# A change to a kernel

A Trainium2 kernel in raw Bass. Each change is traced through the code before it is run; then its result is given, and at the end why.

## The inputs

From the reference program:

~~~python
D_MODEL = 1024
BATCH = 1
SEQ = 256
DEPTH = 2
GRID_W = 64
CTX_LEN = 256
N_MIXERS = 3
EXPAND = 2
D_INNER = EXPAND * D_MODEL
NORM_EPS = 1e-6
RWKV_HEAD = 64
RWKV_HEADS = D_INNER // RWKV_HEAD
RWKV_DECAY_LORA = 64
RWKV_ICLR_LORA = 64
RWKV_VRES_LORA = 32
RWKV_N_MU = 6
RWKV_GN_EPS = 64e-5
HYENA_EMB = 33
HYENA_FILTER_WIDTH = 64
HYENA_SIN_W = 1.0
HYENA_FAST_DECAY = 0.3
HYENA_SLOW_DECAY = 1.5
HYENA_TARGET = 1e-2
HGRN_KEY = 128
HGRN_HEADS = D_INNER // HGRN_KEY
HGRN_VAL = D_INNER // HGRN_HEADS
HGRN_CHUNK = 32
D_MIX = D_MODEL
CHUNK = 128
A_GROUPS = 4
A_WIDTH = D_MIX // 4
A_HEAD = A_WIDTH // A_GROUPS
B_GROUPS = 4
B_WIDTH = D_MIX // 4
CONV_W = 3
C_HEADS = 4
C_WIDTH = D_MIX // 2
C_HEAD = C_WIDTH // C_HEADS
ROPE_BASE = 10000.0
D_PROJ = 2 * A_WIDTH + 3 * B_WIDTH + 4 * C_WIDTH
D_FF = 2816
MACARON = 0.5
EPS = 1e-6
_drawn_inputs = setup_inputs
def setup_inputs(seed=0):
    out = dict(first_inputs(seed))
    for name, value in second_inputs(seed + 1).items():
        if name != "x":
            out[name + "_2"] = value
    return out
def setup_inputs(seed=0):
    import zlib
    import numpy as np
    out = dict(_drawn_inputs(seed))
    spreads = {}
    factors = {'l0_a0': 3.077, 'l0_ln_b': 6.067}
    for name, (base, spread) in spreads.items():
        noise = np.random.default_rng([zlib.crc32(name.encode()), seed]).standard_normal(out[name].shape)
        drawn = base * np.exp(spread * noise) if base else spread * noise
        out[name] = jnp.asarray(drawn.astype(out[name].dtype))
    for name, factor in factors.items():
        out[name] = (out[name] * factor).astype(out[name].dtype)
    return out
~~~

## The kernel

This version passes the check below. Parts that the changes do not touch are left out, as marked.

~~~python
from contextlib import ExitStack
import numpy as np
import concourse.bass as bass
from concourse import mybir
ALU = mybir.AluOpType
# ... lines 6 to 11 stand in the diff
S = 256
NT = S // P
E = 2 * D
ET = E // P
HEAD = 64
LORA = 64
FF = 2816
FT = FF // P
WIDE = 512
EPS = 1e-6
GN_EPS = 64e-5
CH = 64
AW = 256
CW = 512
CHEADS = 4
PROJ = 2 * AW + 3 * AW + 4 * CW
EMB, HW = 33, 64
SLOTS = 4
SMALL = 16 * 14
class Phase:
    def __init__(self, nc, pool):
        self.nc, self.pool, self.used = nc, pool, {}
        self.stack = ExitStack()
    def __enter__(self):
        self.block = self.stack.enter_context(self.nc.Block())
        return self
    def __getitem__(self, name):
        if name not in self.used:
            self.used[name] = self.pool[len(self.used)]
        return self.used[name]
    def __exit__(self, *exc):
        self.stack.__exit__(*exc)
        if exc[0] is None:
            if self.used:
                self.nc.sync.sem_clear(range(self.pool[0].num, self.pool[len(self.used) - 1].num + 1))
            self.nc.all_engine_barrier()
        return False
class Ring:
    def __init__(self, ph, buf):
        self.ph, self.buf, self.pieces = ph, buf, []
        self.counts = [0] * SLOTS
    def load(self, sp, parts, free):
        i = len(self.pieces)
        slot = i % SLOTS
        if i >= SLOTS:
            sp.wait_ge(*free)
        for dst, src in parts(self.buf[:, slot, :]):
            sp.dma_start(dst, src).then_inc(self.ph[f"panel_landed_{slot}"], 16)
            self.counts[slot] += 16
        self.pieces.append(self.counts[slot])
    def wait(self, pe, i):
        pe.wait_ge(self.ph[f"panel_landed_{i % SLOTS}"], self.pieces[i])
        return self.buf[:, i % SLOTS, :]
def chan(v):
    return v.rearrange("(k p) -> p k", p=P)
class Program:
    def __init__(self, nc, ctx, a, out):
        self.nc, self.a, self.out, self.n = nc, a, out, 0
        def sb(name, *shape):
            return ctx.enter_context(nc.sbuf_tensor(name, [P, *shape], F32))
        self.sems = [ctx.enter_context(nc.semaphore(f"s{i}")) for i in range(90)]
        self.psum = ctx.enter_context(nc.psum_tensor("psum", [P, 8, WIDE], F32))
        self.ring = sb("ring", SLOTS, KT * WIDE)
        self.x = sb("x", NT, D)
        self.xn = sb("xn", NT, D)
        self.hT = sb("hT", KT, 2 * S)
# ... lines 78 to 82 left out
        self.gain = sb("gain", KT)
        self.cond = sb("cond", KT, 2)
        self.shift, self.scale = sb("shift", 2, KT), sb("scale", 2, KT)
        self.post = sb("post", D)
# ... lines 87 to 89 left out
    def scratch(self, ctx):
        def sb(*shape):
            self.n += 1
            return ctx.enter_context(self.nc.sbuf_tensor(f"scratch{self.n}", [P, *shape], F32))
        return sb
    def load_start(self):
        nc = self.nc
        with self.phase() as ph:
# ... lines 98 to 108 left out
            def _(act):
# ... lines 110 to 113 left out
                act.activation(self.cond[:, :, :], self.cond[:, :, :], ACT.Silu).then_inc(ph["cond_ready"], 1)
    def norm_dve_stats(self, ph, dve, x, n=NT):
        for t in range(n):
            dve.tensor_tensor_reduce(out=self.xn[:, t, :], in0=x[:, t, :], in1=x[:, t, :], scale=1.0, scalar=0.0,
                                     op0=ALU.mult, op1=ALU.add, accum_out=self.ss[:, t:t + 1]).then_inc(ph["squares"], 1)
        dve.wait_ge(ph["squares"], n)
        dve.tensor_scalar(self.ms[:, 0:n], self.ss[:, 0:n], 1.0 / D, EPS, ALU.mult, ALU.add).then_inc(ph["mean_square"], 1)
    def norm_pool(self, ph, pool, n=NT):
        pool.wait_ge(ph["mean_square"], 1)
        pool.tensor_tensor(self.rstd[:, 0:n], self.ms[:, 0:n], self.half[:, 0:n], ALU.pow).then_inc(ph["rstd_ready"], 1)
    def norm_dve_scale(self, ph, dve, x, n=NT):
# ... lines 125 to 127 left out
    def norm_pe(self, ph, pe, bank=4):
        pe.wait_ge(ph["xn_ready"], NT)
        for k in range(KT):
# ... lines 131 to 133 left out
            mm.then_inc(ph["turned"], 1)
    def norm_act(self, ph, act, scale, bias=None, bank=4, at=0):
        for k in range(KT):
            if k // 2 % 2 == 0:
                act.wait_ge(ph["turned"], (k // 2 + 1) * 2)
                act.activation(self.hT[:, k, at:at + S], self.psum[:, bank + k // 2, k % 2 * S:(k % 2 + 1) * S], ACT.Identity,
                               scale=scale[:, k:k + 1], bias=bias[:, k:k + 1] if bias is not None else 0.0).then_inc(ph["h_even"], 1)
    def norm_dve_turn(self, ph, dve, scale, bias=None, bank=4, at=0):
        for k in range(KT):
            if k // 2 % 2 == 1:
                dve.wait_ge(ph["turned"], (k // 2 + 1) * 2)
                src = self.psum[:, bank + k // 2, k % 2 * S:(k % 2 + 1) * S]
                if bias is None:
                    ins = dve.tensor_scalar(self.hT[:, k, at:at + S], src, scale[:, k:k + 1], None, ALU.mult)
                else:
                    ins = dve.tensor_scalar(self.hT[:, k, at:at + S], src, scale[:, k:k + 1], bias[:, k:k + 1], ALU.mult, ALU.add)
                ins.then_inc(ph["h_odd"], 1)
    def norm_wait(self, ph, eng):
        eng.wait_ge(ph["h_even"], KT // 2)
        eng.wait_ge(ph["h_odd"], KT // 2)
    def mixer(self, l):
        a, psum, hT, ident = self.a, self.psum, self.hT, self.ident
        kp = "a (k p) n -> p (a k) n"
        order = [1280, 1792, 2304, 2816, 0, 512, 1024]
        width = [WIDE] * 6 + [AW]
        with ExitStack() as ctx:
            sb = self.scratch(ctx)
# ... lines 161 to 170 left out
            v, sg = sb(NT, CW), sb(NT, CW)
# ... lines 172 to 179 left out
            with self.phase() as ph:
                ring = Ring(ph, self.ring)
                @ph.block.sync
                def _(sp):
                    for i, (c, w) in enumerate(zip(order, width)):
                        def parts(slot):
                            yield (slot.rearrange("p (k n) -> p k n", n=WIDE)[:, :, 0:w],
                                   a["w_in_2"][bass.ds(l, 1)].rearrange(kp, p=P)[:, :, c:c + w])
                        ring.load(sp, parts, (ph["proj_ready"], [2, 4, 6, 8][i - SLOTS] if i >= SLOTS else 0))
                    for i in range(2):
                        def parts(slot):
                            yield (slot.rearrange("p (k n) -> p k n", n=D),
                                   a["w_out_2"][bass.ds(l, 1)].rearrange(kp, p=P)[:, 4 * i:4 * i + 4, :])
                        ring.load(sp, parts, (ph["proj_ready"], [8, 12][i]))
                @ph.block.scalar
                def _(act):
                    with self.nc.allow_non_contiguous_dma(reason="small vectors"):
                        act.dma_start(self.gain[:, :], a["mix_norm_2"][bass.ds(l, 1)].rearrange("a (k p) -> p (a k)", p=P)).then_inc(ph["gain_in"], 16)
# ... lines 198 to 212 left out
                    self.norm_act(ph, act, self.gain)
                    for t in range(NT):
                        act.wait_ge(ph["proj_ready"], 5 + t)
                        act.activation(v[:, t, :], psum[:, t, :], ACT.Copy).then_inc(ph["v_ready"], 1)
                    for t in range(NT):
                        act.wait_ge(ph["proj_ready"], 7 + t)
                        act.activation(sg[:, t, :], psum[:, 2 + t, :], ACT.Silu).then_inc(ph["gate_ready"], 1)
# ... lines 220 to 223 left out
                    for i in range(3):
                        act.wait_ge(ph["proj_ready"], 11 + i)
                        act.activation(bcx[:, 2 * i:2 * i + 2, :], psum[:, [2, 3, 0][i], :].rearrange("p (c s) -> p c s", c=2), ACT.Copy).then_inc(ph["bcx_ready"], 1)
                @ph.block.gpsimd
                def _(pool):
# ... lines 229 to 231 left out
                    for n, (var_in, out_sem, cnt) in enumerate(((ph["var_a"], ph["rs_a"], 8), (ph["var_c"], ph["rs_c"], 8))):
# ... lines 233 to 235 left out
                def _(dve):
# ... lines 237 to 239 left out
                    self.norm_dve_turn(ph, dve, self.gain)
# ... lines 241 to 272 left out
                    for j in range(8):
                        dve.tensor_scalar(vg[:, j, :], vg[:, j, :], mv[:, j, 0:1], rs[:, j:j + 1], ALU.subtract, ALU.mult).then_inc(ph["va_scaled"], 1)
# ... lines 275 to 306 left out
                    for j in range(8):
                        dve.tensor_scalar(ret[:, j // 4, (j % 4) * P:(j % 4 + 1) * P], rg[j], mv[:, 8 + j, 0:1], rs[:, 8 + j:9 + j],
                                          ALU.subtract, ALU.mult).then_inc(ph["ret_scaled"], 1)
                    dve.wait_ge(ph["gate_ready"], 2)
                    for t in range(NT):
# ... lines 312 to 314 left out
                        dve.tensor_tensor(ret[:, t, :], ret[:, t, :], sg[:, t, :], ALU.mult).then_inc(ph["ret_gated"], 1)
# ... lines 316 to 318 left out
                    for t in range(NT):
                        for n in range(2):
                            dve.wait_ge(ph["out_ready"], 2 * t + n + 1)
                            xs = self.x[:, t, n * WIDE:(n + 1) * WIDE]
                            dve.tensor_tensor(xs, psum[:, 2 * t + n, :], xs, ALU.add).then_inc(ph["x_ready"], 1)
                @ph.block.tensor
                def _(pe):
                    self.norm_pe(ph, pe)
                    self.norm_wait(ph, pe)
                    def panel(i):
                        return ring.wait(pe, i).rearrange("p (k n) -> p k n", n=WIDE)
                    def by_token(i, bank, c0=0, n=WIDE, at=0, one=False):
                        w = panel(i)
                        for t in range(NT):
                            dst = psum[:, bank, at + t * n:at + (t + 1) * n] if one else psum[:, bank + t, :]
                            for k in range(KT):
                                mm = pe.matmul(dst, hT[:, k, t * P:(t + 1) * P], w[:, k, c0:c0 + n], start=(k == 0), stop=(k == KT - 1))
                            if not one or t == NT - 1:
                                mm.then_inc(ph["proj_ready"], 1)
                    def by_channel(i, bank, c0):
                        w = panel(i)
                        for c in range(2):
                            for k in range(KT):
                                mm = pe.matmul(psum[:, bank, c * S:(c + 1) * S], w[:, k, c0 + c * P:c0 + (c + 1) * P], hT[:, k, 0:S],
# ... lines 343 to 389 left out
                    for t in range(NT):
                        for h in range(CHEADS):
                            hs = slice(h * P, (h + 1) * P)
                            mm = pe.matmul(psum[:, 2 + t, hs], pT[:, t, h, :], v[:, t, hs], start=True, stop=(t == 0))
                            if t:
                                mm = pe.matmul(psum[:, 2 + t, hs], qx[:, h, :], kv[:, hs], start=False, stop=True)
                        mm.then_inc(ph["ret_ready"], 1)
                    for t in range(NT):
                        pe.wait_ge(ph["ret_gated"], t + 1)
                        for h in range(CHEADS):
                            mm = pe.transpose(psum[:, 4 + t, h * P:(h + 1) * P], ret[:, t, h * P:(h + 1) * P], ident[:, :])
                        mm.then_inc(ph["yc_turned"], 1)
                    pe.wait_ge(ph["bcx_ready"], 3)
                    pe.wait_ge(ph["va_ready"], 1)
                    pe.wait_ge(ph["ya_ready"], 1)
                    pe.wait_ge(ph["yb_ready"], 1)
                    pe.wait_ge(ph["yc_ready"], 2)
                    w = [ring.wait(pe, 7 + i).rearrange("p (k n) -> p k n", n=D) for i in range(2)]
                    for t in range(NT):
                        for n in range(2):
                            for k in range(KT):
                                mm = pe.matmul(psum[:, 2 * t + n, :], yT[:, k, t * P:(t + 1) * P], w[k // 4][:, k % 4, n * WIDE:(n + 1) * WIDE],
                                               start=(k == 0), stop=(k == KT - 1))
                            mm.then_inc(ph["out_ready"], 1)
    def group_stats(self, ph, dve, groups, bn, mv, var, at, done):
        n = len(groups)
        for j, g in enumerate(groups):
            dve.bn_stats(bn[:, at + j, :], g).then_inc(ph[f"stats_{at}"], 1)
        for j in range(n):
            dve.wait_ge(ph[f"stats_{at}"], j + 1)
            dve.bn_aggr(mv[:, at + j, :], bn[:, at + j, :]).then_inc(ph[f"aggregated_{at}"], 1)
        dve.wait_ge(ph[f"aggregated_{at}"], n)
        dve.tensor_scalar(var[:, at:at + n], mv[:, at:at + n, 1], EPS, None, ALU.add).then_inc(done, 1)
    def finish(self, normed=True):
        x, a = self.x, self.a
        with ExitStack() as ctx:
            gain = ctx.enter_context(self.nc.sbuf_tensor([P, D], F32))
            with self.phase() as ph:
                @ph.block.sync
                def _(sp):
                    if normed:
                        sp.dma_start(gain[:, :], a["final_norm_2"].partition_broadcast(P)).then_inc(ph["gain_in"], 16)
                    for t in range(NT):
                        if normed:
                            sp.wait_ge(ph["y_ready"], t + 1)
                        sp.dma_start(self.out[0, t * P:(t + 1) * P, :], (self.xn if normed else x)[:, t, :]).then_inc(ph["stored"], 16)
                    sp.wait_ge(ph["stored"], 16 * NT)
                if not normed:
                    return
                @ph.block.gpsimd
                def _(pool):
                    self.norm_pool(ph, pool)
                @ph.block.vector
                def _(dve):
                    self.norm_dve_stats(ph, dve, x)
                    dve.wait_ge(ph["rstd_ready"], 1)
                    dve.wait_ge(ph["gain_in"], 16)
                    for t in range(NT):
# ... lines 448 to 463 stand in the diff
                        def parts(slot):
# ... lines 465 to 501 stand in the diff
                            dve.scalar_tensor_tensor(out=self.x[:, t, n * WIDE:(n + 1) * WIDE], in0=psum[:, 4 + 2 * t + n, :],
                                                     scalar=0.5, in1=self.x[:, t, n * WIDE:(n + 1) * WIDE],
                                                     op0=ALU.mult, op1=ALU.add).then_inc(ph["x_ready"], 1)
# ... lines 505 to 536 stand in the diff
            sb = self.scratch(ctx)
            tiles = [sb(P) for _ in range((total + P - 1) // P)]
            with self.phase() as ph:
                @ph.block.sync
                def _(sp):
                    at = n = 0
                    for r in rows:
                        done = 0
                        while done < r.shape[0]:
                            k = min(r.shape[0] - done, P - at % P)
                            sp.dma_start(tiles[at // P][at % P:at % P + k, :], r[done:done + k, :]).then_inc(ph["rows_in"], 16)
                            done, at, n = done + k, at + k, n + 1
                    self.row_loads = n
                @ph.block.tensor
                def _(pe):
                    pe.wait_ge(ph["rows_in"], 16 * self.row_loads)
                    for i, tile in enumerate(tiles):
                        n = min(P, total - i * P)
                        pe.transpose(self.psum[:, i, 0:n], tile[0:n, :], self.ident[0:n, 0:n]).then_inc(ph["rows_turned"], 1)
                @ph.block.vector
                def _(dve):
                    for i in range(len(tiles)):
                        n = min(P, total - i * P)
                        dve.wait_ge(ph["rows_turned"], i + 1)
                        dve.tensor_copy(cols[:, i * P:i * P + n], self.psum[:, i, 0:n]).then_inc(ph["cols_ready"], 1)
    def adaln(self, l, conds):
        a, psum = self.a, self.psum
        with ExitStack() as ctx:
            sb = self.scratch(ctx)
            bias, ada = sb(3 * D), sb(3 * D)
            panels = 3 * D // WIDE
            with self.phase() as ph:
                ring = Ring(ph, self.ring)
                @ph.block.sync
                def _(sp):
                    for j in range(panels):
                        def parts(slot):
                            yield (slot.rearrange("p (k n) -> p k n", n=WIDE),
                                   a["ada_w"][l].rearrange("(k p) n -> p k n", p=P)[:, :, j * WIDE:(j + 1) * WIDE])
                        ring.load(sp, parts, (ph["ada_ready"], j - SLOTS + 1))
                @ph.block.scalar
                def _(act):
                    act.dma_start(bias[0:2, :], a["ada_b"][l].partition_broadcast(2)).then_inc(ph["bias_in"], 16)
                    act.dma_start(self.post[:, :], a["norm_post"][l].partition_broadcast(P)).then_inc(ph["post_in"], 16)
                    with self.nc.allow_non_contiguous_dma(reason="a gain vector"):
                        act.dma_start(self.gain[:, :], chan(a["norm_pre"][l])).then_inc(ph["gain_in"], 16)
                @ph.block.tensor
                def _(pe):
                    for j in range(panels):
                        w = ring.wait(pe, j).rearrange("p (k n) -> p k n", n=WIDE)
                        for k in range(KT):
                            mm = pe.matmul(psum[0:2, j, :], self.cond[:, k, :], w[:, k, :], start=(k == 0), stop=(k == KT - 1))
                        mm.then_inc(ph["ada_ready"], 1)
                    pe.wait_ge(ph["biased"], panels)
                    for k in range(2 * KT):
                        mm = pe.transpose(psum[:, 6, 2 * k:2 * k + 2], ada[0:2, k * P:(k + 1) * P], self.ident[0:2, 0:2])
                    mm.then_inc(ph["ada_turned"], 1)
                    for n in range(2):
                        mm = pe.matmul(psum[:, n, :], self.ones[0:1, :], ada[0:1, 2 * D + n * WIDE:2 * D + (n + 1) * WIDE], start=True, stop=True)
                    mm.then_inc(ph["gate_spread"], 1)
                @ph.block.vector
                def _(dve):
                    dve.wait_ge(ph["bias_in"], 16)
                    for j in range(panels):
                        dve.wait_ge(ph["ada_ready"], j + 1)
                        dve.tensor_tensor(ada[0:2, j * WIDE:(j + 1) * WIDE], psum[0:2, j, :], bias[0:2, j * WIDE:(j + 1) * WIDE], ALU.add).then_inc(ph["biased"], 1)
# ... lines 603 to 605 left out
                    for c in range(conds):
                        dve.tensor_copy(self.shift[:, c, :], cols[:, c, 0:KT]).then_inc(ph["shift_ready"], 1)
                        dve.scalar_tensor_tensor(out=self.scale[:, c, :], in0=cols[:, c, KT:2 * KT], scalar=1.0, in1=self.gain[:, :],
# ... lines 609 to 611 left out
                    for n in range(2):
                        s = slice(n * WIDE, (n + 1) * WIDE)
                        dve.tensor_tensor(self.post[:, s], self.post[:, s], psum[:, n, :], ALU.mult).then_inc(ph["post_ready"], 1)
    def norm_first(self, x, c, at):
        with self.phase() as ph:
            @ph.block.vector
            def _(dve):
                self.norm_dve_stats(ph, dve, x)
                self.norm_dve_scale(ph, dve, x)
                self.norm_dve_turn(ph, dve, self.scale[:, c, :], self.shift[:, c, :], at=at)
# ... lines 622 to 628 left out
            def _(act):
                self.norm_act(ph, act, self.scale[:, c, :], self.shift[:, c, :], at=at)
    def out_first(self, l, uT):
        a, psum = self.a, self.psum
        with self.phase() as ph:
            ring = Ring(ph, self.ring)
            @ph.block.sync
            def _(sp):
                for q in range(ET // 4):
                    def parts(slot):
                        yield (slot.rearrange("p (k n) -> p k n", n=D),
                               a["w_out"][l].rearrange("(k p) n -> p k n", p=P)[:, 4 * q:4 * q + 4, :])
                    ring.load(sp, parts, None)
            @ph.block.tensor
            def _(pe):
                for q in range(ET // 4):
                    w = ring.wait(pe, q).rearrange("p (k n) -> p k n", n=D)
                    for i in range(4):
                        e = 4 * q + i
                        for t in range(NT):
                            for n in range(2):
                                mm = pe.matmul(psum[:, 2 * t + n, :], uT[:, e, t * P:(t + 1) * P], w[:, i, n * WIDE:(n + 1) * WIDE],
# ... lines 651 to 657 left out
            def _(dve):
                o = self.hT[:, :, :].rearrange("p k s -> p (k s)")[:, 0:NT * D].rearrange("p (t d) -> p t d", t=NT)
                for t in range(NT):
                    for n in range(2):
                        dve.wait_ge(ph["out_ready"], 2 * t + n + 1)
                        dve.tensor_copy(o[:, t, n * WIDE:(n + 1) * WIDE], psum[:, 2 * t + n, :]).then_inc(ph["out_copied"], 1)
# ... lines 664 to 672 left out
    def rwkv_mixes(self, mix, lora, cols):
        a, psum, hT = self.a, self.psum, self.hT
        groups = [(0, "r", S), (1, "k", 2 * S), (2, "v", 2 * S), (3, "g", S), (4, "w", 2 * S), (5, "a", 2 * S)]
        with ExitStack() as ctx:
            sb = self.scratch(ctx)
# ... lines 678 to 680 left out
            wl = self.ring[:, 0, 0:KT * 256].rearrange("p (k n) -> p k n", n=256)
            with self.phase() as ph:
# ... lines 683 to 686 left out
                def _(dve):
                    n = 0
                    def diff(dst, other, own):
                        nonlocal n
                        dve.tensor_tensor(dst, other, own, ALU.subtract).then_inc(ph["shifted"], 1)
# ... lines 692 to 696 left out
                    for q in range(4):
                        for k in (2 * q, 2 * q + 1):
                            h, d = hT[:, k, 0:S], xx[:, k, 0:S]
# ... lines 700 to 712 left out
                    for k in range(KT):
                        h, d = hT[:, k, S:2 * S], xx[:, k, S:2 * S]
# ... lines 715 to 721 left out
                    for g, name, w in groups[4:] + groups[:4]:
# ... lines 723 to 725 left out
                        for k in range(KT):
                            dve.scalar_tensor_tensor(out=dst[:, k, 0:w], in0=xx[:, k, 0:w], scalar=cols[:, g * KT + k:g * KT + k + 1],
                                                     in1=hT[:, k, 0:w], op0=ALU.mult, op1=ALU.add).then_inc(ph["mixed"], 1)
# ... lines 729 to 742 left out
    def rwkv_room(self, sb):
        C, XC, BD = self.C, self.XC, self.BD
        room = [self.ring[:, 2:SLOTS, :].rearrange("p s n -> p (s n)"), self.x[:, :, :].rearrange("p t d -> p (t d)")]
        left = [2 * KT * WIDE, NT * D]
        at = [0, 0]
        def carve(*shape):
            n = int(np.prod(shape))
            q = 0 if at[0] + n <= left[0] else 1
            if at[q] + n > left[q]:
                return sb(*shape)[(slice(None),) * (1 + len(shape))]
            v = room[q][:, at[q]:at[q] + n]
            at[q] += n
            names = "abc"[:len(shape)]
            if len(shape) > 1:
                v = v.rearrange(f"p ({' '.join(names)}) -> p {' '.join(names)}", **{c: n for c, n in zip(names, shape)})
# ... lines 758 to 761 left out
        r.w = self.ring[:, 1, :].rearrange("p (k j n) -> p k j n", j=4, n=P)
        bk = self.ring[:, 0, :].rearrange("p (q c n) -> p q c n", q=4, n=BD)
        r.btok, r.ktok = [bk[:, z] for z in range(2)], [bk[:, 2 + z] for z in range(2)]
        r.U = [self.hT[:, 2 * z:2 * z + 2, :].rearrange("p k (c n) -> p (k c) n", n=BD) for z in range(2)]
        r.T = [self.hT[:, 4 + 2 * z:6 + 2 * z, :].rearrange("p k (c n) -> p (k c) n", n=BD) for z in range(2)]
# ... lines 767 to 781 left out
        r.cur, r.ln, r.D = sb(10), sb(2), sb(2, C)
# ... lines 783 to 787 left out
    def rwkv_step(self, r, head, tail, mix, lora, prm, uT):
        a, psum, ident = self.a, self.psum, self.ident
# ... lines 790 to 793 left out
        heads = (slice(0, CH), slice(CH, P))
# ... lines 795 to 806 left out
        with self.phase() as ph:
# ... lines 808 to 825 left out
            def _(pe):
                def project():
# ... lines 828 to 836 left out
                    def rank(what, z, b):
                        zs = slice(LORA * z, LORA * z + LORA)
# ... lines 839 to 956 left out
                if doing_tail:
                    for z in range(2):
# ... lines 959 to 964 left out
                        for q, src in enumerate((r.bbd[z], r.kbd[z])):
# ... lines 966 to 990 left out
            def _(act):
                def take():
                    act.wait_ge(ph["proj_ready"], 1)
                    act.activation(r.K, psum[:, 4, :], ACT.Copy).then_inc(ph["k_ready"], 1)
# ... lines 995 to 1002 left out
                    act.activation(r.Rr, psum[:, 5, 0:S], ACT.Copy).then_inc(ph["r_ready"], 1)
                    act.activation(r.G, psum[:, 5, S:2 * S], ACT.Copy).then_inc(ph["graw_ready"], 1)
# ... lines 1005 to 1017 left out
                if doing_head:
                    for j in range(4):
                        act.wait_ge(ph["b_turned"], j + 1)
                        act.activation(four(r.B[j // 2], j % 2), bank(j), ACT.Copy).then_inc(ph["b_ready"], 1)
                    for m in range(LEVELS):
                        for j in range(4):
# ... lines 1024 to 1027 left out
                            act.activation(four(r.T[z], half), bank((4 if m == 0 else 0) + j), ACT.Copy).then_inc(ph["t_level"], 1)
                    for n in range(C):
                        for z in range(2):
# ... lines 1031 to 1034 left out
                            act.activation(r.Rs[z], psum[:, z, 0:BD], ACT.Copy).then_inc(ph[f"rhs_{z}"], 1)
                        for z in range(2):
                            c = order[z][n]
                            if 0 < n < C - 1:
                                act.activation(r.DS[z], r.St[z], ACT.Copy, scale=r.D[:, z, c:c + 1]).then_inc(ph[f"ds_{z}"], 1)
# ... lines 1040 to 1043 left out
                if doing_tail:
                    act.wait_ge(ph["proj_ready"], 4)
                    act.wait_ge(ph["zeroed"], 1)
                    for h in range(2):
                        act.activation(r.vbd[heads[h], :, h * CH:(h + 1) * CH], chunks(psum[heads[h], 6, :]), ACT.Copy).then_inc(ph["v_ready"], 1)
                    if doing_head:
                        act.wait_ge(ph["bonus_read"], 1)
                    act.activation(r.V, psum[:, 6, 0:S], ACT.Copy).then_inc(ph["v_ready"], 1)
                    for z in range(2):
                        act.wait_ge(ph["l_ready"], 2 * z + 2)
                        act.activation(r.E3[z], r.L[z], ACT.Exp, scale=DECAY).then_inc(ph["e_ready"], 1)
                        act.wait_ge(ph["lex_ready"], z + 1)
                        act.activation(r.E1[z], r.L[z], ACT.Exp, scale=-DECAY).then_inc(ph["e_ready"], 1)
                        act.activation(r.E2[z], r.E2[z], ACT.Exp, scale=-DECAY).then_inc(ph["e_ready"], 1)
                    for q in range(2):
                        act.wait_ge(ph["v_turned"], q + 1)
                        act.activation(four(r.Vt, q), bank(4 + q), ACT.Copy).then_inc(ph["vt_ready"], 1)
# ... lines 1061 to 1063 left out
                if doing_tail:
                    for z in range(2):
                        for q in range(4):
                            act.wait_ge(ph["tok_turned"], 4 * z + q + 1)
                            act.activation(four((r.btok, r.ktok)[q // 2][z], q % 2), bank((4, 5, 7, 2)[q]), ACT.Copy).then_inc(ph["tok_ready"], 1)
            @ph.block.gpsimd
            def _(pool):
# ... lines 1071 to 1085 left out
                for z in range(2):
                    pool.wait_ge(ph["l_ready"], 2 * z + 2)
                    pool.tensor_tensor(r.E2[z], r.L[z], r.sig[z], ALU.subtract).then_inc(ph["lex_ready"], 1)
                    pool.wait_ge(ph["kd_scaled"], z + 1)
                    pool.tensor_tensor(r.kd[z], r.kd[z], r.K, ALU.mult).then_inc(ph["kd_ready"], 1)
                for z in range(2):
# ... lines 1092 to 1102 left out
                    for h in range(2):
                        hs, cs = heads[h], slice(h * CH, (h + 1) * CH)
# ... lines 1105 to 1119 left out
            def _(dve):
# ... lines 1121 to 1149 left out
                if doing_head:
# ... lines 1151 to 1173 left out
                    for n in range(C):
# ... lines 1175 to 1181 left out
                        for z in range(2):
# ... lines 1183 to 1188 left out
                            if n == 0:
                                dve.tensor_scalar(r.St[z], psum[:, z, 2 * BD:3 * BD], r.D[:, z, c:c + 1], None, ALU.mult).then_inc(ph[f"state_{z}"], 1)
                            else:
                                dve.wait_ge(ph[f"ds_{z}"], n)
                                dve.scalar_tensor_tensor(out=r.St[z], in0=psum[:, z, 2 * BD:3 * BD], scalar=r.D[:, z, c:c + 1], in1=r.DS[z],
# ... lines 1194 to 1207 left out
                if doing_head:
                    dve.wait_ge(ph["mean_made"], 1)
                    dve.wait_ge(ph["y_ready"], 2)
                    dve.tensor_tensor(r.yn, r.y, psum[:, 0, 0:S], ALU.subtract).then_inc(ph["centred"], 1)
                    dve.wait_ge(ph["centred"], 1)
                    dve.tensor_tensor(r.y, r.yn, r.yn, ALU.mult).then_inc(ph["squared"], 1)
                if doing_tail:
                    dve.wait_ge(ph["kk_ready"], 1)
                    dve.wait_ge(ph["zeroed"], 2 if doing_head else 8)
                    for z in range(2):
                        dve.wait_ge(ph["e_ready"], 3 * z + 3)
                        for h in range(2):
                            hs, cs = heads[h], slice(h * CH, (h + 1) * CH)
# ... lines 1221 to 1224 left out
                        dve.tensor_copy(r.D[:, z, :], chunks(r.E1[z])[:, :, CH - 1 if z == 0 else 0]).then_inc(ph["ar_laid"], 1)
# ... lines 1226 to 1261 left out
    def rwkv_layer(self):
# ... lines 1263 to 1265 left out
        with ExitStack() as ctx:
            u_dram = self.nc.dram_tensor("u_scratch", [P, ET, S], F32, kind="Internal").ap()
            with ExitStack() as inner:
                sb = self.scratch(inner)
# ... lines 1270 to 1272 left out
                def rows(name):
                    v = a[name]
                    if len(v.shape) == 2:
# ... lines 1276 to 1279 left out
                with ExitStack() as early:
                    ctx_x = self.scratch(early)(NT, D)
                    with self.phase() as ph:
                        @ph.block.sync
                        def _(sp):
                            sp.dma_start(ctx_x[:, :, :], a["ctx"][0].rearrange("(t p) d -> p t d", p=P)).then_inc(ph["ctx_in"], 16)
# ... lines 1286 to 1289 left out
                with ExitStack() as cst:
                    sb = self.scratch(cst)
# ... lines 1292 to 1310 left out
            uT = self.scratch(ctx)(ET, S)
# ... lines 1312 to 1318 left out
    def hyena_hidden(self, hdn):
        a, psum = self.a, self.psum
# ... lines 1321 to 1323 left out
        with ExitStack() as ctx:
            sb = self.scratch(ctx)
            z, w1, w23 = sb(S), sb(W), sb(2, W)
            b, turns = sb(4), sb(S)
            with self.phase() as ph:
                @ph.block.sync
                def _(sp):
                    sp.dma_start(z[0:EMB, :], a["k_pos"]).then_inc(ph["hidden_in"], 16)
                    sp.dma_start(w1[0:EMB, :], a["l1_f_w1"]).then_inc(ph["hidden_in"], 16)
                    for j, name in enumerate(("l1_f_w2", "l1_f_w3")):
                        sp.dma_start(w23[0:W, j, :], a[name]).then_inc(ph["hidden_in"], 16)
                    with self.nc.allow_non_contiguous_dma(reason="64-element vectors"):
                        for j, name in enumerate(("l1_f_b1", "l1_f_b2", "l1_f_b3", "l1_sin_freq")):
# ... lines 1337 to 1367 left out
    def hyena_tiles(self, i, U, hdn, prm, dft, idft, uT):
        a, psum, hT, ident = self.a, self.psum, self.hT, self.ident
        with ExitStack() as ctx:
            sb = self.scratch(ctx)
# ... lines 1372 to 1379 left out
            w = self.ring[:, :, :].rearrange("p s (k j n) -> p s k j n", j=4, n=P)
            COL = (2, 1, 0, 3)
            assert U <= SLOTS
            with self.phase() as ph:
# ... lines 1384 to 1396 left out
                def _(pe):
                    def piece(u, j):
# ... lines 1399 to 1404 left out
                        for k in range(KT):
                            mm = pe.matmul(psum[:, bank, (j % 2) * S:(j % 2 + 1) * S], w[:, u, k, j, :], hT[:, k, 0:S], start=(k == 0), stop=(k == KT - 1))
# ... lines 1407 to 1448 left out
                def _(act):
                    def load(u):
                        if u >= U:
                            return
                        b, d = 2 * (u % 2), u % 2
                        act.wait_ge(ph["edges"], 2)
                        act.wait_ge(ph["proj_ready"], 4 * u + 2)
                        if u >= 2:
                            act.wait_ge(ph["tile_done"], u - 1)
                        act.activation(pad[d][:, 0:2, 1:S + 1], psum[:, b, :].rearrange("p (j s) -> p j s", j=2), ACT.Copy).then_inc(ph["copied"], 1)
                        act.wait_ge(ph["proj_ready"], 4 * u + 4)
                        act.activation(pad[d][:, 2, 1:S + 1], psum[:, b + 1, 0:S], ACT.Copy).then_inc(ph["copied"], 1)
                        act.activation(gate[d][:, :], psum[:, b + 1, S:2 * S], ACT.Silu).then_inc(ph["copied"], 1)
                    load(0)
                    for u in range(U):
                        act.wait_ge(ph["ut_made"], u + 1)
                        act.activation(ut[u % 2][:, :, :], psum[:, 5, 0:S].rearrange("p (t n) -> p t n", t=NT), ACT.Copy).then_inc(ph["ut_ready"], 1)
# ... lines 1466 to 1468 left out
                        act.activation(AB[:, :, :], psum[:, 6, :].rearrange("p (q s) -> p q s", q=2), ACT.Copy).then_inc(ph["ab_ready"], 1)
# ... lines 1470 to 1472 left out
                        act.activation(Yf[:, :, :], psum[:, 4, :].rearrange("p (q n) -> p q n", q=4), ACT.Copy).then_inc(ph["yf_ready"], 1)
                        load(u + 1)
# ... lines 1475 to 1479 left out
                def _(dve):
# ... lines 1481 to 1483 left out
                    for u in range(U):
# ... lines 1485 to 1493 left out
                        dve.tensor_tensor(fdif[:, :, :], hw[:, :, 1, :], hw[:, :, 0, :], ALU.subtract).then_inc(ph["fdif_ready"], 1)
# ... lines 1495 to 1519 left out
                        dve.tensor_tensor(Y[:, 1, :], m2[:, 0, :], m1[:, 1, :], ALU.subtract).then_inc(ph["spectrum_ready"], 1)
# ... lines 1521 to 1531 left out
    def hyena_layer(self):
# ... lines 1533 to 1536 left out
        with ExitStack() as ctx:
            sb = self.scratch(ctx)
            uT = sb(ET, S)
            with ExitStack() as inner:
                sb = self.scratch(inner)
                prm, hdn = sb(13 * ET), sb(S)
                dft, idft = sb(NT, 2 * S), sb(4, S)
                def rows(name):
                    v = a[name]
                    if len(v.shape) == 2:
# ... lines 1547 to 1560 left out
def build(nc, a, out, parts=("first", "second")):
    with ExitStack() as ctx:
        prog = Program(nc, ctx, a, out)
        prog.load_start()
        if "rwkv" in parts or "first" in parts:
            prog.rwkv_layer()
        if "hyena" in parts or "first" in parts:
            prog.hyena_layer()
        if "second" in parts or "ffn" in parts or "mixer" in parts:
            with nc.Fori(0, 2 if "second" in parts else 1) as l:
                if "mixer" not in parts:
                    prog.ffn(l, "ffn1_norm_2", "ffn1_w_gate_2", "ffn1_w_up_2", "ffn1_w_down_2")
                if "ffn" not in parts:
                    prog.mixer(l)
                if "second" in parts:
                    prog.ffn(l, "ffn2_norm_2", "ffn2_w_gate_2", "ffn2_w_up_2", "ffn2_w_down_2")
        prog.finish("second" in parts)
# ... lines 1578 to 1593 left out
    before = np.stack([j[:, None] < j[None, :], j[:, None] > j[None, :]])
# ... lines 1595 to 1624 left out
_INS = ["x", "c", "ctx", "c_ctx", "ada_w", "ada_b", "norm_pre", "norm_post", "w_out",
# ... lines 1626 to 1630 left out
def kernel(**inputs):
# ... lines 1632 to 1636 left out
    for name, v in {**given, **constants()}.items():
        arrays[f"in_{name}"] = v
        a[name] = nc.dram_tensor(f"in_{name}", v.shape, mybir.dt.from_np(v.dtype), kind="ExternalInput").ap()
    out = nc.dram_tensor("out_0", (1, S, D), F32, kind="ExternalOutput").ap()
# ... lines 1641 to 1643 left out
~~~

## The check

Each version is built for the chip and then run in the instruction-level simulator with its race detector on. The run must end, and the outputs must be finite and agree with the reference within bounds. A version can fail by a data race, a semaphore race, a deadlock, NaN or inf, wrong values, a read of memory that it has not written, or a refusal by the build. The simulator fills memory that was never written with NaN and refuses most reads of bytes that still belong to an earlier tile.

## Change 1, to the kernel above

~~~diff
--- before.py
+++ after.py
@@ -6,6 +6,7 @@
 ACT = mybir.ActivationFunctionType
 AX = mybir.AxisListType
 F32 = mybir.dt.float32
+F32R = mybir.dt.float32r
 P = 128
 D = 1024
 KT = D // P
@@ -448,16 +449,22 @@
                         dve.scalar_tensor_tensor(out=self.xn[:, t, :], in0=x[:, t, :], scalar=self.rstd[:, t:t + 1], in1=gain[:, :],
                                                  op0=ALU.mult, op1=ALU.mult).then_inc(ph["y_ready"], 1)
     def ffn(self, l, norm, wg, wu, wd):
-        a = self.a
-        psum, hT = self.psum, self.hT
+        a, psum = self.a, self.psum
         kp = "a (k p) n -> p (a k) n"
+        GRAN, BUFS = D, 4
+        panels, per = FF // S, KT * WIDE // GRAN
+        granules = panels * per + FT
         with ExitStack() as ctx:
-            hid = ctx.enter_context(self.nc.sbuf_tensor([P, FT, S], F32))
-            sg = ctx.enter_context(self.nc.sbuf_tensor([P, 2, S], F32))
+            def split_pair(*shape):
+                self.n += 1
+                return [ctx.enter_context(self.nc.sbuf_tensor(f"part{self.n}{c}", [P, *shape], F32R)) for c in "hl"]
+            w_hi, w_lo = split_pair(BUFS, GRAN)
+            h_hi, h_lo = split_pair(KT, S)
+            hid_hi, hid_lo = split_pair(FT, S)
+            sb = self.scratch(ctx)
+            sg, hid = sb(2, S), sb(2, S)
             with self.phase() as ph:
                 ring = Ring(ph, self.ring)
-                panels = FF // S
-                dn = 4
                 @ph.block.sync
                 def _(sp):
                     for j in range(panels):
@@ -465,37 +472,71 @@
                             slot = slot.rearrange("p (k n) -> p k n", n=WIDE)
                             for w, o in ((wg, 0), (wu, S)):
                                 yield slot[:, :, o:o + S], a[w][bass.ds(l, 1)].rearrange(kp, p=P)[:, :, j * S:(j + 1) * S]
-                        ring.load(sp, parts, (ph["pair_ready"], 2 * (j - SLOTS + 1)))
-                    for q, f0 in enumerate(range(0, FT, dn)):
-                        n = min(dn, FT - f0)
+                        ring.load(sp, parts, (ph["w_split"], per * (j - SLOTS + 1)))
+                    for q, f0 in enumerate(range(0, FT, per)):
+                        n = min(per, FT - f0)
                         def parts(slot):
                             yield (slot[:, 0:n * D].rearrange("p (k n) -> p k n", n=D),
                                    a[wd][bass.ds(l, 1)].rearrange(kp, p=P)[:, f0:f0 + n, :])
-                        i = panels + q - SLOTS
-                        ring.load(sp, parts, (ph["pair_ready"], 2 * (i + 1)) if i < panels else (ph["down_used"], i - panels + 1))
+                        ring.load(sp, parts, (ph["w_split"], per * (panels + q - SLOTS + 1)))
                 @ph.block.scalar
                 def _(act):
                     with self.nc.allow_non_contiguous_dma(reason="a gain vector"):
                         act.dma_start(self.gain[:, :], a[norm][bass.ds(l, 1)].rearrange("a (k p) -> p (a k)", p=P)).then_inc(ph["gain_in"], 16)
+                    def round_weights(g):
+                        w = ring.wait(act, g // per)
+                        if g >= BUFS:
+                            act.wait_ge(ph["w_used"], g - BUFS + 1)
+                        act.activation(w_hi[:, g % BUFS, :], w[:, g % per * GRAN:(g % per + 1) * GRAN], ACT.Copy).then_inc(ph["w_rounded"], 1)
+                    round_weights(0)
                     act.wait_ge(ph["gain_in"], 16)
-                    self.norm_act(ph, act, self.gain)
-                    for f in range(FT):
-                        act.wait_ge(ph["pair_ready"], f + 1)
-                        if f >= 2:
-                            act.wait_ge(ph["hid_ready"], f - 1)
-                        act.activation(sg[:, f % 2, :], psum[:, f % 4, 0:S], ACT.Silu).then_inc(ph["silu_ready"], 1)
+                    for k in range(KT):
+                        act.wait_ge(ph["turned"], (k // 2 + 1) * 2)
+                        act.activation(h_hi[:, k, :], psum[:, 4 + k // 2, k % 2 * S:(k % 2 + 1) * S], ACT.Copy, scale=self.gain[:, k:k + 1]).then_inc(ph["h_rounded"], 1)
+                    for g in range(1, granules):
+                        j = g // per - 2
+                        if g % per == per - 1 and 0 <= j < panels:
+                            act.wait_ge(ph["w_used"], per * (j + 1))
+                            if j:
+                                act.wait_ge(ph["hid_made"], 2 * j)
+                            for i in range(2):
+                                act.activation(sg[:, i, :], psum[:, j % 2 * 4 + 2 * i, 0:S], ACT.Silu).then_inc(ph["silu_ready"], 1)
+                        round_weights(g)
                 @ph.block.gpsimd
                 def _(pool):
                     self.norm_pool(ph, pool)
                 @ph.block.vector
                 def _(dve):
+                    def rest_of_weights(g):
+                        dve.wait_ge(ph["w_rounded"], g + 1)
+                        w = self.ring[:, g // per % SLOTS, g % per * GRAN:(g % per + 1) * GRAN]
+                        dve.tensor_tensor(w_lo[:, g % BUFS, :], w, w_hi[:, g % BUFS, :], ALU.subtract).then_inc(ph["w_split"], 1)
                     self.norm_dve_stats(ph, dve, self.x)
                     self.norm_dve_scale(ph, dve, self.x)
+                    rest_of_weights(0)
                     dve.wait_ge(ph["gain_in"], 16)
-                    self.norm_dve_turn(ph, dve, self.gain)
-                    for f in range(FT):
-                        dve.wait_ge(ph["silu_ready"], f + 1)
-                        dve.tensor_tensor(hid[:, f, :], sg[:, f % 2, :], psum[:, f % 4, S:2 * S], ALU.mult).then_inc(ph["hid_ready"], 1)
+                    for k in range(KT):
+                        dve.wait_ge(ph["h_rounded"], (k // 2 + 1) * 2)
+                        dve.scalar_tensor_tensor(out=h_lo[:, k, :], in0=psum[:, 4 + k // 2, k % 2 * S:(k % 2 + 1) * S], scalar=self.gain[:, k:k + 1],
+                                                 in1=h_hi[:, k, :], op0=ALU.mult, op1=ALU.subtract).then_inc(ph["h_split"], 1)
+                    for g in range(1, granules):
+                        j = g // per - 2
+                        if g % per == per - 1 and 0 <= j < panels:
+                            for i in range(2):
+                                f = 2 * j + i
+                                dve.wait_ge(ph["silu_ready"], f + 1)
+                                if j:
+                                    dve.wait_ge(ph["hid_split"], f - 1)
+                                dve.tensor_tensor(hid[:, i, :], sg[:, i, :], psum[:, j % 2 * 4 + 2 * i + 1, 0:S], ALU.mult).then_inc(ph["hid_made"], 1)
+                            for i in range(2):
+                                f = 2 * j + i
+                                dve.wait_ge(ph["hid_made"], f + 1)
+                                dve.tensor_copy(hid_hi[:, f, :], hid[:, i, :]).then_inc(ph["hid_rounded"], 1)
+                            for i in range(2):
+                                f = 2 * j + i
+                                dve.wait_ge(ph["hid_rounded"], f + 1)
+                                dve.tensor_tensor(hid_lo[:, f, :], hid[:, i, :], hid_hi[:, f, :], ALU.subtract).then_inc(ph["hid_split"], 1)
+                        rest_of_weights(g)
                     for t in range(NT):
                         for n in range(2):
                             dve.wait_ge(ph["down_ready"], 2 * t + n + 1)
@@ -505,32 +546,40 @@
                 @ph.block.tensor
                 def _(pe):
                     self.norm_pe(ph, pe)
-                    self.norm_wait(ph, pe)
                     for j in range(panels):
-                        w = ring.wait(pe, j).rearrange("p (k n) -> p k n", n=WIDE)
-                        for i in range(S // P):
-                            f = j * (S // P) + i
-                            if f >= 4:
-                                pe.wait_ge(ph["hid_ready"], f - 3)
-                            for o in (0, S):
-                                for k in range(KT):
-                                    mm = pe.matmul(psum[:, f % 4, o:o + S], w[:, k, o + i * P:o + (i + 1) * P], hT[:, k, 0:S],
-                                                   start=(k == 0), stop=(k == KT - 1))
-                            mm.then_inc(ph["pair_ready"], 1)
-                    for q, f0 in enumerate(range(0, FT, dn)):
-                        w = ring.wait(pe, panels + q).rearrange("p (k n) -> p k n", n=D)
-                        n_f = min(dn, FT - f0)
-                        for i in range(n_f):
-                            f = f0 + i
-                            pe.wait_ge(ph["hid_ready"], f + 1)
-                            for t in range(NT):
-                                for n in range(2):
-                                    mm = pe.matmul(psum[:, 4 + 2 * t + n, :], hid[:, f, t * P:(t + 1) * P],
-                                                   w[:, i, n * WIDE:(n + 1) * WIDE], start=(f == 0), stop=(f == FT - 1))
-                                    if f == FT - 1:
-                                        mm.then_inc(ph["down_ready"], 1)
-                        if q < (FT + dn - 1) // dn - 1:
-                            mm.then_inc(ph["down_used"], 1)
+                        for q in range(per):
+                            g = j * per + q
+                            hi, lo = (w[:, g % BUFS, :].rearrange("p (k n) -> p k n", n=WIDE) for w in (w_hi, w_lo))
+                            pe.wait_ge(ph["w_split"], g + 1)
+                            if q == 0 and j >= 2:
+                                pe.wait_ge(ph["hid_made"], 2 * (j - 1))
+                            for kk in range(2):
+                                k = 2 * q + kk
+                                if j == 0:
+                                    pe.wait_ge(ph["h_split"], k + 1)
+                                for i in range(2):
+                                    for o in (0, S):
+                                        at = slice(o + i * P, o + (i + 1) * P)
+                                        for n, (w, h) in enumerate(((hi, h_hi), (hi, h_lo), (lo, h_hi))):
+                                            mm = pe.matmul(psum[:, j % 2 * 4 + 2 * i + o // S, 0:S], w[:, kk, at], h[:, k, :],
+                                                           start=(k == 0 and n == 0), stop=(k == KT - 1 and n == 2))
+                            mm.then_inc(ph["w_used"], 1)
+                    for f in range(FT):
+                        g = panels * per + f
+                        pe.wait_ge(ph["w_split"], g + 1)
+                        pe.wait_ge(ph["hid_split"], f + 1)
+                        if f == 0:
+                            pe.wait_ge(ph["hid_made"], FT - 2)
+                        for t in range(NT):
+                            for n in range(2):
+                                ws = slice(n * WIDE, (n + 1) * WIDE)
+                                for m, (h, w) in enumerate(((hid_hi, w_hi), (hid_hi, w_lo), (hid_lo, w_hi))):
+                                    mm = pe.matmul(psum[:, 4 + 2 * t + n, :], h[:, f, t * P:(t + 1) * P], w[:, g % BUFS, ws],
+                                                   start=(f == 0 and m == 0), stop=(f == FT - 1 and m == 2))
+                                if f == FT - 1:
+                                    mm.then_inc(ph["down_ready"], 1)
+                        if f < FT - 1:
+                            mm.then_inc(ph["w_used"], 1)
     def turn_rows(self, rows, cols):
         total = sum(r.shape[0] for r in rows)
         with ExitStack() as ctx:
~~~

### Trace

1. Hunks in order.
 - Top: adds the name `F32R`.
 - Tiles: `w_hi`/`w_lo` [P,4,1024], `h_hi`/`h_lo` [P,8,256], `hid_hi`/`hid_lo` [P,22,256], all F32R, and F32 `sg`, `hid` [P,2,256]. `hT` leaves `ffn`.
 - Sync: the free condition of ring pieces becomes `w_split`.
 - Act: `round_weights` (`w_rounded`), `h_hi` (`h_rounded`), Silu per panel.
 - DVE: `rest_of_weights` (`w_split`), `h_lo` (`h_split`), then `hid_made`, `hid_rounded`, `hid_split`.
 - PE: three products per block, gate/up in banks 0-3 or 4-7 by panel parity, down in banks 4-7, `w_used`.

2. Constants. `per` = 8·512/1024 = 4, `panels` = 11, `granules` = 44 + 22 = 66. A ring slot holds 4096 words, four granules; in gate/up granule q holds k = 2q and 2q+1, each 512 wide, which is the PE's `k = 2 * q + kk` with the view `(k n)`, n = 512. For down pieces one granule is one f row of 1024. Granule 44 is piece 11, granule 65 is piece 16; there are ceil(22/4) = 6 down pieces, 11 to 16. The last has n = 2, granules 64 and 65. The indices agree.

3. Space. New tiles are 32 + 16 + 44 + 4 = 96 KiB. Printed permanent tiles: ring 64, `x` 8, `xn` 8, `hT` 16, `post` 4, about 100 KiB. That is 196 KiB against about 208 KiB usable. Lines 78 to 82 and 87 to 89 are left out, so the total cannot be formed; the visible part leaves about 12 KiB for what look like small constants.

4. Could a ring slot be refilled while it is read? Piece 4 waits `w_split` >= 4·(4−4+1) = 4, granules 0-3, all of piece 0. Piece 16 waits 4·13 = 52, granules through 51, piece 12, the earlier tenant of slot 0. Each `w_split` is raised by the DVE reader, which waited on `w_rounded`, so the act reader of the granule is finished too. Act itself uses `ring.wait(act, g // per)`, the full landed count (32 per gate/up pair, 16 per down piece). The DVE has no landed wait of its own, but `dve.wait_ge(ph["w_rounded"], g + 1)` carries act's. Since the next load into a slot is gated, no partial DMA increments mix.

5. Are `w_hi` and `w_lo` buffers reused early? Granule 4 goes into buffer 0 after `w_used` >= 1; granule 65 after >= 62. `w_used` rises 44 + 21 = 65 times, so every wait can be met. The PE raises it on the granule's last matmul, and the Trainium skill (TensorE) says matmuls complete in program order. The PE waited `w_split` >= g+1 beforehand, so the DVE read of `w_hi` and write of `w_lo` are included. The DVE's new write of `w_lo` follows act's new `w_rounded`, hence the same `w_used`.

6. Turned h in banks 4-7. Act waits `turned` 2, 2, 4, 4, …, so the PE has left bank 4 + k//2. The DVE waits `h_rounded` >= 2, 2, 4, 4, …; for k = 0 both act reads of bank 4 are done while act moves to bank 5. No two engines meet in a bank. `gain` is guarded by `gain_in` on both engines. The PE waits `h_split` >= k+1 in panel 0, and that follows `h_hi` through `h_rounded`, so removing `norm_wait` loses nothing.

7. Panel 1 writes banks 4-7: does it overwrite turned values still being read? In panel 0, q = 3, kk = 1 the PE has waited `h_split` >= 8, the last reader of bank 7. It is closed.

8. Accumulation. Bank = `j % 2 * 4 + 2 * i + o // S`: four banks, one group each, starting at k = 0, n = 0 and ending at k = 7, n = 2. Interleaving across kk, i, o never puts two open groups in one bank. Down has four groups in banks 4, 5, 6, 7, starting at f = 0, m = 0.

9. Gate/up reads. Act at g = 11 (j = 0) waits `w_used` >= 4, panel 0 complete, and reads banks 0 and 2. The DVE reads banks 1 and 3 after `silu_ready`. Panel 2 rewrites banks 0-3 after `hid_made` >= 2; middle j = 5 waits 8, which is panels 0-3, and panel 3 had banks 4-7. Last j = 10 waits 18, panel 8. Since `hid_made` comes after `silu_ready`, act's reads are covered.

10. `sg` reuse: act at j waits `hid_made` >= 2j, both reads of panel j−1. `hid` reuse: f = 2 waits `hid_split` >= 1, f = 3 waits >= 2, f = 21 waits >= 20; each is the last reader of that half. Within the panel, the copy waits `hid_made` and the subtraction waits `hid_rounded`, as needed because a same-engine read after write is unsafe on VectorE.

11. Can the engines block one another? The PE at granule 8 wants `hid_made` 2, made at DVE g = 11. That needs act through round 10, wanting `w_used` 7; the PE has given 8. In general the PE at 4j wants the product made at g = 4j+3; earlier rounds reach 4j+2 and want `w_used` 4j−1, while 4j exists. Act's Silu there wants only 4(j−1). At granule 44 the PE wants `hid_made` 20, panel 9, made at g = 47; round 46 wants 43, and 44 has been given. Panel 10 is made at g = 51; round 50 wants 47, so the PE must finish granules 44-46 (f = 0-2), and these need `hid_split` only 3. Progress holds to granule 65.

12. The start: round 0 needs only piece 0. `rest_of_weights(0)` stands after the norm scaling and before `h_lo`; act's rounding of 0 precedes its `turned` waits, so no cycle forms.

13. Down banks. Panel 9 (odd) used banks 4-7; `hid_made` >= 20 covers its readers. Panel 10 uses banks 0-3, so its late reads at g = 51 do not meet the down matmuls. The tail reads bank 4 + 2t + n after `down_ready` while the PE is on a later bank. `hid_hi`/`hid_lo` row f are ready at `hid_split` >= f+1.

14. Legality. Both operands of every new matmul are F32R in SBUF, output F32 in PSUM at most 512 wide; stationary 128 wide. Writers of F32R are ScalarE and VectorE, whose output dtype does the rounding. VectorE takes at most one PSUM tensor per instruction. `ACT.Copy` with a pointer scale already stands in `rwkv_step`. The Trainium skill does not say how float32r rounds or accumulates.

15. Values. hi·hi + hi·lo + lo·hi drops only lo·lo, and lo holds the residue of the fp32 value. `h_lo` is psum·gain − `h_hi`, the matching sign. Gate is o = 0, Silu; up is o = S; product order is unchanged. Should float32r keep about half of the mantissa, the dropped term is near fp32 rounding.

16. Semaphore clears come at phase exit as elsewhere; the names number far below 90, and each new count has one incrementing engine.

17. Weighing: no ordering or liveness fault is found. The riskiest new access is the down matmul into banks 4-7 while panel work is still being read, closed by `pe.wait_ge(ph["hid_made"], FT - 2)`. Remaining doubt lies in the unformed space total and float32r precision. The forecast is a pass.

Verdict before the run: it passes the check (chance of passing: 85 in 100).

### Result

The version passed the check.

## Why change 1 passed

A near version failed with a data race:

~~~text
PsumBankConflict: PSUM bank conflict (core 0): PE WRITE(psum) and the earlier Activation READ(psum) both use PSUM bank 4, partitions 0-31, and nothing orders them: the earlier instruction is Activation instruction #1492 and engine PE is only synchronized with Activation instructions through #1489.
Prior Instruction I-4976 : ACT Activation wait:S[s11]>=18 out=[dt.float32@scratch88_set:[[512, 128], [1, 256]]] in=[dt.float32@psum_set+2048:[[4096, 128], [1, 256]], 0, 1, 0] func=ActivationFunctionType.Silu  update:S[s10]++1
[cut]
~~~

From that version to this one:

~~~diff
--- before.py
+++ after.py
@@ -570,5 +570,5 @@
                         pe.wait_ge(ph["hid_split"], f + 1)
                         if f == 0:
-                            pe.wait_ge(ph["h_split"], KT)
+                            pe.wait_ge(ph["hid_made"], FT - 2)
                         for t in range(NT):
                             for n in range(2):
~~~

The place that could most easily break is the turn from gate/up to down. Panel 9 leaves its four products in banks 4-7, and the first down matmuls, at f = 0, overwrite banks 4-7. ScalarE and VectorE read panel 9 only at granule 47, while the down matmuls start at granule 44. `pe.wait_ge(ph["hid_made"], FT - 2)` holds PE for count 20, that is panels 0 to 9. Each `hid_made` is raised by the VectorE read itself, after a `silu_ready` wait, so both readers are covered.

The near version waited on `h_split` for KT there, a count already met in panel 0. Its other waits at f = 0, `w_split` 45 and `hid_split` 1, also come before granule 47. The message names the pair: a PE write and a Silu read of bank 4. The Silu's offset 2048 is 4·512 words, and its wait for 18 is `hid_made` 2·9, panel 9. PE was ordered through Activation #1489, likely the rounding of granule 44; the Silu is #1492, three later.

The rule, from the message and the Trainium skill's PSUM page, is that two engines' accesses to one bank and quadrant must be ordered.

The trace in hindsight. The forecast was right. Step 13 decided it: "`hid_made` >= 20 covers its readers", with step 11 showing that this wait can be met (round 46 wants `w_used` 43, and 44 has been given). Step 17 named the same access and line as the riskiest, which the near version's run confirms. Step 3 could not form the space total because lines are left out, and step 6 takes the `turned` counts from a partly unseen `norm_pe`. The pass settles that the build found the space and that float32r values stay within bounds in the simulator; it says nothing of the chip's rounding, which is not run.

To carry over. When matmuls of a new stage reuse PSUM banks whose earlier results are read several granules late, check that the wait before the first overwrite counts the last readers of the latest tenant, and not a count already met in an earlier use of those banks.
